# A change to a kernel

A Trainium2 kernel in Tile. Each change is traced through the code before it is run; then its result is given, and at the end why.

## The inputs

From the reference program:

~~~python
D_MODEL = 2048
BATCH = 1
SEQ = 256
DEPTH = 1
DEC_BATCH = 8
DEC_SEQ = 1
PAST_LEN = 2048
PAGE_SIZE = 128
D_A = 512
S5_GROUP = 16
G_A = D_A // S5_GROUP
P_A = 64
D_B = 512
H_B = 8
GM_CHUNK = 128
D_C = 1024
HD_C = 64
H_C = D_C // HD_C
N_C = 128
G_C = 2
K_C = 4
SSD_CHUNK = 128
D_XBC = D_C + 2 * G_C * N_C
D_FF = 5632
K_F = 3
N_IN = D_A + 2 * D_B + D_C + D_XBC + H_C + 3 * D_MODEL
EPS = 1e-6
kernel_name = "hybrid_s5_gmlp_ssd_convffn_step"
_first_inputs = setup_inputs
_narrow_inputs = setup_inputs
~~~

The reference program's inputs, by name, type and shape:

~~~text
x_prompt: float32 [1, 256, 2048]
x_sample: float32 [8, 1, 2048]
c_prompt: float32 [1, 2048]
c_sample: float32 [8, 2048]
state_s5_re: float32 [1, 8, 32, 64]
state_s5_im: float32 [1, 8, 32, 64]
state_ssm: float32 [1, 8, 16, 64, 128]
state_ssd_conv: float32 [1, 8, 3, 1536]
state_ffn_conv: float32 [1, 8, 2, 11264]
w_mod: float32 [1, 2048, 12288]
b_mod: float32 [1, 12288]
g_mix: float32 [1, 2048]
w_in: float32 [1, 2048, 10256]
s5_lam_re: float32 [1, 32, 64]
s5_lam_im: float32 [1, 32, 64]
s5_log_dt: float32 [1, 32]
s5_b_re: float32 [1, 32, 64, 16]
s5_b_im: float32 [1, 32, 64, 16]
s5_c_re: float32 [1, 32, 16, 64]
s5_c_im: float32 [1, 32, 16, 64]
s5_d: float32 [1, 512]
s5_w_glu: float32 [1, 512, 512]
gm_g_v: float32 [1, 512]
gm_w_s: float32 [1, 8, 128, 128]
gm_b_s: float32 [1, 8, 128]
ssd_conv_w: float32 [1, 4, 1536]
ssd_conv_b: float32 [1, 1536]
ssd_dt_bias: float32 [1, 16]
ssd_a_log: float32 [1, 16]
ssd_d: float32 [1, 16]
ssd_g_norm: float32 [1, 1024]
w_pa: float32 [1, 512, 2048]
w_pb: float32 [1, 512, 2048]
w_pc: float32 [1, 1024, 2048]
w_out: float32 [1, 2048, 2048]
g_ffn: float32 [1, 2048]
ffn_w_up: float32 [1, 2048, 11264]
ffn_conv_w: float32 [1, 3, 11264]
ffn_conv_b: float32 [1, 11264]
ffn_w_down: float32 [1, 5632, 2048]
g_final: float32 [2048]
~~~

## The kernel

This version passes the check below. Parts that the changes do not touch are left out, as marked.

~~~python
import math
from collections import deque
import numpy as np
import concourse.bass as bass
import concourse.tile as tile
from concourse import mybir
from concourse.masks import make_identity
F32 = mybir.dt.float32
F32R = mybir.dt.float32r
BF16 = mybir.dt.bfloat16
AF = mybir.ActivationFunctionType
ALU = mybir.AluOpType
AX = mybir.AxisListType
PSUM = bass.MemoryType.PSUM
DRAM = bass.MemoryType.DRAM
P = 128
D = 2048
KD = 16
NP = 256
NB = 8
T = NP + NB
NH = 16
NST = 16
EPS = 1e-6
AHEAD = 3
BRK = None
SHARED = ("w_pb", "w_ga", "w_pa", "w_z")
NFF = 44
NGA = 4
FFP = [(0, 24), (24, 20)]
KSTEPS = [(0, 2), (2, 2), (4, 4), (8, 4), (12, 4)]
PAR = [("b_mod", 96), ("g_mix", 16), ("g_ffn", 16), ("g_final", 16), ("lam_re", 16), ("lam_im", 16),
       ("log_dt", 16), ("s5_d", 4), ("g_v", 4), ("cw", 48), ("cb", 12), ("ssd_d", 8), ("g_norm", 8),
       ("ws00", 4), ("bs0", 4), ("fcw", 264), ("fcb", 88), ("dtb", 1), ("alog", 1)]
PAR_OFF = {}
# ... lines 36 to 39 left out
NPAR = _o
NPAR1 = 112
def _feat(a):
    return np.asarray(a).reshape(-1, P).T
def _pieces(w, kk):
    K, N = w.shape
    a = w.reshape(K // (P * kk), kk, P, N // 256, 256).transpose(3, 0, 2, 1, 4)
    return np.ascontiguousarray(a).reshape(-1, P, kk * 256)
DT = -1
def cuts(nk):
    n = 4 // nk
    out = [[DT]]
    for lo, hi in ((0, 6), (6, 12 + NGA)):
        out += [list(range(a, min(a + n, hi))) for a in range(lo, hi, n)]
    return out[1:] + out[:1]
def pack(i):
    f = lambda n: np.asarray(i[n])
    z32 = lambda *s: np.zeros(s, np.float32)
    A = {}
# ... lines 59 to 70 left out
    ua, ub, vb, z, xbc, dt, ga, gb, gc = np.split(
        wi, np.cumsum([512, 512, 512, 1024, 1536, 16, 2048, 2048]), axis=1)
# ... lines 73 to 93 left out
    st = lambda a: np.asarray(a).reshape(NST, P).T
    par = z32(P, NPAR)
    def put(n, a):
        o, w = PAR_OFF[n]
        par[: a.shape[0], o:o + w] = a
# ... lines 99 to 139 left out
OUTS = {"y": (4, P, 4 * T), "s5p": (P, 32), "s5s": (P, 256), "ssm_p": (P, 1024), "ssm_s": (8, P, 1024),
# ... lines 141 to 148 left out
    xt = o["xtail"].reshape(P, 12, 11).transpose(2, 1, 0).reshape(11, 1536)
# ... lines 150 to 160 left out
def build(tc, I, O):
    nc = tc.nc
    V, S, G, TE = nc.vector, nc.scalar, nc.gpsimd, nc.tensor
    from contextlib import ExitStack
    es = ExitStack()
    pool = lambda name, bufs, **kw: es.enter_context(tc.tile_pool(name=name, bufs=bufs, **kw))
    cst = pool("cst", 1)
    qp = pool("qp", 24)
    wp = pool("wp", 8)
    rp = pool("rp", 3)
    rm = pool("rm", 7)
    hp = pool("hp", 4)
    pg = pool("pg", 3, space=PSUM)
    pm = pool("pm", 2, space=PSUM)
    dr = pool("dr", 1, space=DRAM)
    uid = [0]
    def nm(s):
        uid[0] += 1
        return f"{s}{uid[0]}"
    def Q(name, dt=F32):
        return qp.tile([P, 4, T], dt, tag="q", name=nm(name))
    def Q1k(name, dt=F32):
        return qp.tile([P, 1024], dt, tag="q", name=nm(name))
    def RM(name):
        return rm.tile([P, 1024], F32, tag="rm", name=nm(name))
    def W(name, shape, dt=F32):
        return wp.tile(shape, dt, tag="w", name=nm(name))
    def PM(name):
        return pm.tile([P, 512], F32, tag="m", name=nm(name))
    def PG():
        return pg.tile([P, 2, 512], F32, tag="g", name=nm("pg"))
    def mult(o, a, b, e=V):
        e.tensor_tensor(o, a, b, op=ALU.mult)
    def add(o, a, b, e=V):
        e.tensor_tensor(o, a, b, op=ALU.add)
    def sub(o, a, b, e=V):
        e.tensor_tensor(o, a, b, op=ALU.subtract)
    def stt(o, a, s, b, op0, op1):
        V.scalar_tensor_tensor(o, a, s, b, op0=op0, op1=op1)
    def ts(o, a, s1, op0, s2=None, op1=None, e=V):
        if s2 is None:
            e.tensor_scalar(o, a, s1, None, op0=op0)
        else:
            e.tensor_scalar(o, a, s1, s2, op0=op0, op1=op1)
    def act(o, a, f, **kw):
        S.activation(o, a, f, **kw)
    def mm(o, l, r, start, stop, **kw):
        TE.matmul(o, l, r, start=start, stop=stop, skip_group_check=True, **kw)
    ident = cst.tile([P, P], F32, name="ident")
    make_identity(nc, ident)
    ones = cst.tile([P, P], F32, name="ones")
    V.memset(ones, 1.0)
    par = cst.tile([P, NPAR], F32, name="par")
    def pv(n, lo=0, hi=None):
        o, w = PAR_OFF[n]
        return par[:, o + lo:o + (w if hi is None else hi)]
    x = []
    for j in range(4):
        x.append(Q("x"))
        nc.sync.dma_start(x[j], I["x"][j])
    cT = W("cT", [P, KD, 9])
    nc.sync.dma_start(cT, I["c"])
    nc.sync.dma_start(par[:, :NPAR1], I["par"][:, :NPAR1])
    cs = cst.tile([P, KD, 32], F32, name="cs")
    V.memset(cs, 0.0)
    act(cs[:, :, :9], cT, AF.Silu)
    mod = cst.tile([P, 96, 9], F32, name="mod")
    def load_w(src, kk, n, e=V):
        raw = rp.tile([P, kk, n], F32, tag="raw", name=nm("raw"))
        nc.sync.dma_start(raw, src.rearrange("p (k n) -> p k n", k=kk))
        hi = hp.tile([P, kk, n], F32R, tag="hi", name=nm("hi"))
        act(hi, raw, AF.Copy)
        lo = hp.tile([P, kk, n], F32R, tag="lo", name=nm("lo"))
        sub(lo, raw, hi.bitcast(F32), e)
        return hi, lo
    ahead = deque()
    queue = deque()
    def prefetch(n=AHEAD):
        while queue and len(ahead) <= n:
            ahead.append(load_w(*queue.popleft()))
    def take():
        prefetch()
        return ahead.popleft()
    def gemm_piece(ps, w, X, k0, kk, nt, start, stop, c0=0):
        hi, lo = w
        for j in range(nt):
            c = slice(c0 + 128 * j, c0 + 128 * j + 128)
            for i in range(kk):
                xh, xl = X(k0 + i)
                o = ps[:, j, :T]
                mm(o, hi[:, i, c], xh, start and i == 0, False)
                mm(o, hi[:, i, c], xl, False, False)
                mm(o, lo[:, i, c], xh, False, stop and i == kk - 1)
    def rstd_of(ps, n, width=T):
        v = W("rv", [P, width])
        ts(v, ps, 1.0 / n, ALU.mult, EPS, ALU.add)
        y = W("ry", [P, width])
        act(y, v, AF.Sqrt)
        V.reciprocal(y, y)
        t = W("rt", [P, width])
        stt(t, y, -0.5, y, ALU.mult, ALU.mult)
        mult(t, t, v)
        r = W("rstd", [P, width])
        stt(r, t, 1.5, y, ALU.add, ALU.mult)
        return r
    def split(hi, lo, t):
        act(hi, t, AF.Copy)
        sub(lo, t, hi.bitcast(F32))
    mod_ps, mod_ev = {}, {}
    def mod_load(s_, nk, sec, i):
        raw = RM("rawm")
        nc.sync.dma_start(raw, I[f"w_m{s_}"][2 * nk * sec + i])
        return raw.rearrange("p (k n) -> p k n", k=8 // nk)
    def mod_part(sec, i, nk, raw):
        if i == 0:
            mod_ps[sec] = PM("mod")
        ps = mod_ps[sec]
        for j in range(8 // nk):
            k = 8 // nk * i + j
            c = k % 4
            mm(ps[32 * c:32 * c + 32, :128 * nk], cs[:, k, :], raw[:, j, :], k < 4, k >= KD - 4,
               tile_position=(0, 32 * c))
    def mod_fin(sec, k0, n):
        ps = mod_ps.pop(sec)
        ev = W("mev", [P, 512])
        act(ev[:, :n], ps[:, :n], AF.Copy)
        mod_ev[0] = ev
        pt = PM("modT")
        nt = n // 128
        for t in range(nt):
            TE.transpose(pt[:, 128 * t:128 * t + 128], ev[:, 128 * t:128 * t + 128], ident)
        f = 16 * sec + k0
        m = mod[:, f:f + nt, :]
        V.tensor_reduce(m, pt[:, :n].rearrange("p (t g c) -> p t c g", t=nt, g=4)[:, :, :9, :],
                        axis=AX.X, op=ALU.add)
        add(m, m, pv("b_mod", f, f + nt).unsqueeze(2).to_broadcast([P, nt, 9]))
    def mod_gen(s_, k0, nk, depth):
        pp = max(2, nk // 2)
# ... lines 299 to 312 left out
    def mod_sec(sec, depth=1, get=RM, kk=2):
        ps = None
        got = deque()
        ns = KD // kk
        for i in range(ns + depth + 1):
# ... lines 318 to 345 left out
            yield kk
    def modulate(k0, nk, xq, rstd, gname, s_sh, s_sc, hi, lo):
        sh = mod[:, 16 * s_sh + k0:16 * s_sh + k0 + nk, :]
        sc = mod[:, 16 * s_sc + k0:16 * s_sc + k0 + nk, :]
# ... lines 350 to 366 left out
    fill = deque()
    credit = [0.0]
    def pump(us):
        credit[0] += us
        while fill and credit[0] > 0:
# ... lines 372 to 377 left out
            except StopIteration:
                fill.popleft()
        if not fill:
            credit[0] = 0.0
    def finish(g):
        while g in fill:
            try:
                next(fill[0])
            except StopIteration:
                fill.popleft()
    mods = deque()
    mcredit = [0.0]
    def mpump(n):
        mcredit[0] += n
        while mods and mcredit[0] >= 1:
            try:
                mcredit[0] -= next(mods[0])
            except StopIteration:
                mods.popleft()
        if not mods:
            mcredit[0] = 0.0
    def mfinish(g):
        while g in mods:
            try:
                next(mods[0])
            except StopIteration:
                mods.popleft()
    rstd0 = cst.tile([P, T], F32, name="rstd0")
    def sum_tok(pt, sqs, first, last):
        for i, sq in enumerate(sqs):
            for b, t0 in enumerate((0, 128, T - 128)):
                mm(pt[:, b:b + 1], sq[:, t0:t0 + 128], ones[:, :1], first and i == 0 and b == 0,
                   last and i == len(sqs) - 1)
        return pt
    def rstd_tok(pt, PM=PM):
        w = W("rtk", [P, 4, 3])
        v, y, t, r = (w[:, i, :] for i in range(4))
        ts(v, pt[:, :3], 1.0 / D, ALU.mult, EPS, ALU.add)
        act(y, v, AF.Sqrt)
        V.reciprocal(y, y)
        stt(t, y, -0.5, y, ALU.mult, ALU.mult)
        mult(t, t, v)
        stt(r, t, 1.5, y, ALU.add, ALU.mult)
        dg = W("dg", [P, T])
        ts(dg[:, :128], ident, r[:, 0:1], ALU.mult)
        ts(dg[:, 128:NP], ident, r[:, 1:2], ALU.mult)
        ts(dg[:, NP:], ident[:, 120:128], r[:, 2:3], ALU.mult)
        ps = PM("rsb")
        mm(ps[:, :T], ones, dg, True, True)
        return ps[:, :T]
    def first_sq():
        sq = []
        for j in range(4):
            sq.append(Q("sq"))
            act(sq[j], x[j], AF.Square)
            if j:
                add(sq[0], sq[0], sq[j])
        h = sq[0][:, :2, :]
        add(h, h, sq[0][:, 2:, :])
        return [h[:, 0, :], h[:, 1, :]]
    def exp_acc(o, a, n):
        k = W("ek", [P, n])
        r = W("er", [P, n])
        M = 12582912.0
        ts(k, a, 1.4426950408889634, ALU.mult, M, ALU.add)
        ts(k, k, M, ALU.subtract)
        stt(r, k, -0.693359375, a, ALU.mult, ALU.add)
        stt(r, k, 2.12194440e-4, r, ALU.mult, ALU.add)
        p2 = W("ep", [P, n], BF16)
        act(p2, k, AF.Exp, scale=math.log(2.0))
# ... lines 448 to 452 left out
    s5sm = cst.tile([P, 4, 16], F32, name="s5sm")
    mag, th = s5sm[:, 0, :], s5sm[:, 1, :]
    dt5, tmp5 = s5sm[:, 2, :], s5sm[:, 3, :]
    trig = cst.tile([P, 2, 8, 16], F32, name="trig")
    h0s5 = cst.tile([P, 2, 16, NB], F32, name="h0s5")
    s5po = cst.tile([P, 2, 16], F32, name="s5po")
    tabs = {}
    s5t = {}
    def gen_s5_prep():
# ... lines 462 to 474 left out
        M = 12582912.0
# ... lines 476 to 500 left out
        a_r = cst.tile([P, 16], F32, name="a_r")
        a_i = cst.tile([P, 16], F32, name="a_i")
# ... lines 503 to 566 left out
    def gen_s5(ua):
        bbT, cT5 = s5t["bbT"], s5t["cT"]
        a_r, a_i = s5t["a"]
        hd = cst.tile([P, 2, 16, NB], F32, name="hds5")
        arb = a_r.unsqueeze(2).to_broadcast([P, 16, NB])
        aib = a_i.unsqueeze(2).to_broadcast([P, 16, NB])
        t = W("s5d", [P, 16, NB])
        mult(hd[:, 0], h0s5[:, 0], arb)
        mult(t, h0s5[:, 1], aib)
        sub(hd[:, 0], hd[:, 0], t)
        mult(hd[:, 1], h0s5[:, 1], arb)
        mult(t, h0s5[:, 0], aib)
        add(hd[:, 1], hd[:, 1], t)
        yield 1
        y = Q("s5y")
        pys, bus = {}, {}
        def read_in(p):
            u, o = divmod(2 * p, 4)
            bus[p] = []
            for r in range(2):
                pb = PG()
                for s in range(2):
                    k = 32 * (o + s)
                    mm(pb[:, s, :T], bbT[k:k + 32, r, u, :], ua[k:k + 32, u, :], True, True, tile_position=(k, 0))
                bu = W("s5b", [P, 2, T])
                act(bu, pb[:, :, :T], AF.Copy)
                bus[p].append(bu)
        def read_out(p):
            u, o = divmod(2 * p, 4)
            if o == 0:
                pys[u] = PM("s5py")
            hh = bus.pop(p)
            for r in range(2):
                for s in range(2):
                    k = 32 * (o + s)
                    mm(pys[u][k:k + 32, :T], cT5[:, r, 2 * p + s, :], hh[r][:, s, :], r == 0, r == 1,
                       tile_position=(0, k))
            if o == 2:
                stt(y[:, u, :], ua[:, u, :], pv("s5_d", u, u + 1), pys.pop(u)[:, :T], ALU.mult, ALU.add)
        v4 = lambda a: a[:, :, :NP].rearrange("p s (c t) -> p s c t", c=2)
        ini = cst.tile([P, 6, 2], F32, name="s5ini")
        read_in(0)
        for p in range(8):
            u, o = divmod(2 * p, 4)
            st = slice(2 * p, 2 * p + 2)
            C, Sn = (a[:, o:o + 2, :].unsqueeze(2).to_broadcast([P, 2, 2, 128]) for a in tabs[u])
            yield BRK
            br, bi = bus[p]
            gr, gi = (W(n, [P, 2, NP]) for n in ("s5gr", "s5gi"))
            mult(v4(gr), v4(br), Sn)
            mult(v4(gi), v4(bi), Sn)
            mult(v4(br), v4(br), C)
            mult(v4(bi), v4(bi), C)
            yield 2.4
            add(br[:, :, :NP], br[:, :, :NP], gi)
            sub(bi[:, :, :NP], bi[:, :, :NP], gr)
            for r, b in enumerate((br, bi)):
                add(hd[:, r, st, :], hd[:, r, st, :], b[:, :, NP:])
            yield 1.2
            for c in range(2):
                k = slice(128 * c, 128 * c + 128)
                if c:
                    er, ei = gr[:, :, 127], gi[:, :, 127]
                    cc, ss = trig[:, 0, 7, st], trig[:, 1, 7, st]
                    mult(ini[:, 0, :], ei, ss)
                    mult(ini[:, 1, :], ei, cc)
# ... lines 633 to 636 left out
                for s in range(2):
                    rb = mag[:, 2 * p + s:2 * p + s + 1].to_broadcast([P, 128])
                    for r, (b, g) in enumerate(((br, gr), (bi, gi))):
                        V.tensor_tensor_scan(g[:, s, k], rb, b[:, s, k], ini[:, 4 + r, s:s + 1] if c else 0.0,
                                             op0=ALU.mult, op1=ALU.add)
                yield 1.8
            if p:
                read_out(p - 1)
            if p < 7:
                read_in(p + 1)
            mult(v4(br), v4(gr), C)
            mult(v4(bi), v4(gi), C)
            mult(v4(gr), v4(gr), Sn)
            mult(v4(gi), v4(gi), Sn)
            yield 2.4
            sub(br[:, :, :NP], br[:, :, :NP], gi)
            add(bi[:, :, :NP], bi[:, :, :NP], gr)
            for r, b in enumerate((br, bi)):
                S.copy(b[:, :, NP:], hd[:, r, st, :])
                S.copy(s5po[:, r, st], b[:, :, NP - 1])
            yield 1.2
        yield BRK
        yield BRK
        read_out(7)
        yield 0.4
        nc.gpsimd.dma_start(O["s5s"], hd)
        nc.gpsimd.dma_start(O["s5p"], s5po)
        act(y, y, AF.Gelu_apprx_tanh)
        hi, lo = Q("s5h", F32R), Q("s5l", F32R)
        split(hi, lo, y)
        yield 1.2
        yield BRK
        oh, ol = Q("oah", F32R), Q("oal", F32R)
        oA["a"] = (oh, ol)
        for g in range(2):
            ps = PG()
            gemm_piece(ps, load_w(I["w_glu"][g], 4, 256), lambda k: (hi[:, k, :], lo[:, k, :]), 0, 4, 2, True, True)
            sg = W("glu", [P, 2, T])
            act(sg, ps[:, :, :T], AF.Sigmoid)
            c = slice(2 * g, 2 * g + 2)
            mult(sg, sg, y[:, c, :])
            split(oh[:, c, :], ol[:, c, :], sg)
            yield 2.5
            yield BRK
    def gen_gm(ub, vb):
        wsT = Q1k("wsT")
        nc.sync.dma_start(wsT, I["wsT"])
        w3 = wsT.rearrange("p (h i) -> p h i", h=8)
        G.affine_select(out=w3, in_=w3, compare_op=ALU.is_ge, fill=0.0, base=0,
                        pattern=[[0, 8], [1, 128]], channel_multiplier=-1)
        bs = W("bs", [P, 4, 128])
        nc.sync.dma_start(bs, I["bs"])
        act(vb, vb, AF.Gelu_apprx_tanh)
        act(ub, ub, AF.Gelu_apprx_tanh)
        ps = PM("vss")
        for k in range(0, 4, 2):
            sq = W("vsq", [P, 2, T])
            act(sq, vb[:, k:k + 2, :], AF.Square)
            yield BRK
            for j in range(2):
                mm(ps[:, :T], ones, sq[:, j, :], k + j == 0, k + j == 3)
        rs = rstd_of(ps[:, :T], 512)
        yield 2.5
        for k in range(4):
            stt(vb[:, k, :], vb[:, k, :], pv("g_v", k, k + 1), rs, ALU.mult, ALU.mult)
        nc.gpsimd.dma_start(O["vn"].rearrange("p (k b) -> p k b", k=4), vb[:, :, NP:])
        yield 1.4
        yield BRK
        d = W("gmd", [P, 4, NB])
        for k in range(4):
            ts(d[:, k, :], vb[:, k, NP:], pv("ws00", k, k + 1), ALU.mult, pv("bs0", k, k + 1), ALU.add)
        mult(ub[:, :, NP:], ub[:, :, NP:], d)
        for c in range(2):
            pt = PM("vT")
            for k in range(4):
                TE.transpose(pt[:, 128 * k:128 * k + 128], vb[:, k, 128 * c:128 * c + 128], ident)
            vT = W("vT", [P, 512])
            act(vT, pt, AF.Copy)
            yield BRK
            po = PM("gms")
            pov = po.rearrange("p (k i) -> p k i", k=4)
            for h in range(8):
                o = 64 * (h % 2)
                mm(pov[o:o + 64, h // 2, :], vT[:, 64 * h:64 * h + 64], w3[:, h, :], True, True,
                   tile_position=(0, o))
            yield BRK
            t = W("gmt", [P, 4, 128])
            add(t, pov, bs)
            u = ub[:, :, 128 * c:128 * c + 128]
            mult(u, u, t)
            yield 1.3
        oh, ol = Q("obh", F32R), Q("obl", F32R)
        oA["b"] = (oh, ol)
        split(oh, ol, ub)
        yield 1.2
    xsb = {}
    def gen_ssd(raws, dtr):
        scb = W("scb", [P, 12, 3, NB])
        nc.sync.dma_start(scb, I["scb"])
        nc.gpsimd.dma_start(O["scb_o"], scb)
        tail = W("xtail", [P, 12, 11])
        pre = W("pre", [P, 12, NB])
        t = W("pret", [P, 12, NB])
        cw = lambda k: pv("cw", 12 * k, 12 * k + 12)
        for k in range(3):
            wb = cw(k).unsqueeze(2).to_broadcast([P, 12, NB])
            mult(pre if k == 0 else t, scb[:, :, k, :], wb)
            if k:
                add(pre, pre, t)
        yield 1
        for i in range(3):
            V.tensor_copy(tail[:, 4 * i:4 * i + 4, :], raws[i][:, :, T - 11:])
            cv = Q("cv")
            xsb[i] = cv
            for j in range(4):
                f = 4 * i + j
                act(cv[:, j, :], raws[i][:, j, :], AF.Identity, bias=pv("cb", f, f + 1),
                    scale=pv("cw", 36 + f, 37 + f))
                for d in (1, 2, 3):
                    w = 12 * (3 - d) + f
                    stt(cv[:, j, d:NP], raws[i][:, j, 0:NP - d], pv("cw", w, w + 1), cv[:, j, d:NP],
                        ALU.mult, ALU.add)
                yield 1.1
            add(cv[:, :, NP:], cv[:, :, NP:], pre[:, 4 * i:4 * i + 4, :])
            act(cv, cv, AF.Silu)
        nc.gpsimd.dma_start(O["xtail"], tail)
        dt = cst.tile([16, T], F32, name="dt")
        X_ = W("dx", [16, T])
        ts(X_, dtr[:16, :], pv("dtb")[:16], ALU.add)
        e = W("de", [16, T])
        ts(e, X_, -1.0, ALU.mult)
        V.tensor_tensor(e, e, X_, op=ALU.min)
        act(e, e, AF.Exp)
        s = W("ds", [16, T])
        ts(s, e, 2.0, ALU.add)
        V.reciprocal(s, s)
        mult(s, s, e)
        s2 = W("ds2", [16, T])
        mult(s2, s, s)
        p = W("dp", [16, T])
        ts(p, s2, 1.0 / 17, ALU.mult)
        for k in (15, 13, 11, 9, 7, 5, 3):
            stt(p, p, 1.0 / k, s2, ALU.add, ALU.mult)
        stt(p, p, 1.0, s, ALU.add, ALU.mult)
        ts(X_, X_, 0.0, ALU.max)
        stt(dt, p, 2.0, X_, ALU.mult, ALU.add)
        yield 6
        na = cst.tile([16, 1], F32, name="na")
        act(na, pv("alog")[:16], AF.Exp)
        ts(na, na, -1.0, ALU.mult)
        da = W("da", [16, T])
        ts(da, dt, na, ALU.mult)
        csum = cst.tile([16, T], F32, name="csum")
        on = ones[:16, :]
        for c in range(2):
            k = slice(128 * c, 128 * c + 128)
            V.tensor_tensor_scan(csum[:, k], on, da[:, k], 0.0, op0=ALU.mult, op1=ALU.add)
        dd = cst.tile([16, 2, NB], F32, name="dd")
        V.tensor_copy(dd[:, 0, :], dt[:, NP:])
        act(dd[:, 1, :], da[:, NP:], AF.Exp)
        xsb["dd"] = dd
        yield BRK
        csd = dr.tile([2, 16, 128], F32, name="csd")
        nc.gpsimd.dma_start(csd.rearrange("c h t -> h c t"), csum[:, :NP].rearrange("h (c t) -> h c t", c=2))
        tk = cst.tile([P, 2, 2, 16], F32, name="tk")
        pt = PM("tk")
        for q_, a in enumerate((dt, csum)):
            for c in range(2):
                TE.transpose(pt[:, 32 * q_ + 16 * c:32 * q_ + 16 * c + 16], a[:, 128 * c:128 * c + 128],
                             ident[:16, :16])
        act(tk, pt[:, :64].rearrange("p (q c h) -> p q c h", q=2, c=2), AF.Copy)
        yield 2
        bc = xsb[2]
        yield BRK
        yield BRK
        Bt = W("Bt", [P, 2, 2, 128])
        CB = W("CB", [P, 2, 2, 128])
        cg = [(c, g, slice(128 * c, 128 * c + 128), slice(256 * c + 128 * g, 256 * c + 128 * g + 128))
              for c in range(2) for g in range(2)]
        pt = PM("Bt")
        for c, g, k, o in cg:
            TE.transpose(pt[:, o], bc[:, g, k], ident)
        yield BRK
        act(Bt, pt.rearrange("p (c g i) -> p c g i", c=2, g=2), AF.Copy)
        yield BRK
        pt = PM("CB")
        for c, g, k, o in cg:
            mm(pt[:, o], bc[:, g, k], bc[:, 2 + g, k], True, True)
        yield BRK
        act(CB, pt.rearrange("p (c g i) -> p c g i", c=2, g=2), AF.Copy)
        CBf = CB.rearrange("p c g i -> p (c g) i")
        G.affine_select(out=CBf, in_=CBf, compare_op=ALU.is_ge, fill=0.0, base=0,
                        pattern=[[0, 4], [1, 128]], channel_multiplier=-1)
        yv = [Q("yv"), Q("yv")]
        xsb["yv"] = yv
        hprev = Q1k("hprev")
        for c in range(2):
            k = slice(128 * c, 128 * c + 128)
            csb = []
            for g in range(2):
                b = Q1k("csb")
                nc.gpsimd.dma_start(b, csd[c, 8 * g:8 * g + 8, :].rearrange("h t -> (h t)").unsqueeze(0)
                                    .to_broadcast([P, 1024]))
                csb.append(b.rearrange("p (h t) -> p h t", h=8))
            de = W("de", [P, 2, 16])
            dtt, cst_ = tk[:, 0, c, :], tk[:, 1, c, :]
            for g in range(2):
                h = slice(8 * g, 8 * g + 8)
                sub(de[:, 0, h], csb[g][:, :, 127], cst_[:, h])
                V.tensor_copy(de[:, 1, h], csb[g][:, :, 127])
            act(de, de, AF.Exp)
            dw = W("dw", [P, 16])
            mult(dw, de[:, 0, :], dtt)
            for g in range(2):
                xdt, xw = W("xdt", [P, 512]), W("xw", [P, 512])
                pt = PM("xT")
                for j in range(4):
                    TE.transpose(pt[:, 128 * j:128 * j + 128], xsb[g][:, j, k], ident)
                pv3 = pt.rearrange("p (h q) -> p h q", h=8)
                hs = slice(8 * g, 8 * g + 8)
                mult(xdt.rearrange("p (h q) -> p h q", h=8), pv3,
                     dtt[:, hs].unsqueeze(2).to_broadcast([P, 8, 64]))
                mult(xw.rearrange("p (h q) -> p h q", h=8), pv3,
                     dw[:, hs].unsqueeze(2).to_broadcast([P, 8, 64]))
                yield 1.4
                py = PM("ypy")
                pyv = py.rearrange("p (t i) -> p t i", t=4)
                L = Q1k("L").rearrange("p (h i) -> p h i", h=8)
                for h in range(8):
                    hh = 8 * g + h
                    ts(L[:, h, :], csb[g][:, h, :], cst_[:, hh:hh + 1], ALU.subtract, 0.0, ALU.min)
                    if h % 4 == 3:
                        yield 0.8
                act(L, L, AF.Exp)
                mult(L, L, CB[:, c, g, :].unsqueeze(1).to_broadcast([P, 8, 128]))
                yield 1.2
                if c == 1:
                    act(csb[g], csb[g], AF.Exp)
                    mult(csb[g], csb[g], bc[:, 2 + g, k].unsqueeze(1).to_broadcast([P, 8, 128]))
                    yield 1.2
                yield BRK
                for h in range(8):
                    hh = 8 * g + h
                    o = 64 * (h % 2)
                    out = pyv[o:o + 64, h // 2, :]
                    mm(out, xdt[:, 64 * h:64 * h + 64], L[:, h, :], True, c == 0, tile_position=(0, o))
                    if c == 1:
                        mm(out, hprev[:, 64 * hh:64 * hh + 64], csb[g][:, h, :], False, True,
                           tile_position=(0, o))
                for j in range(4):
                    f = 4 * g + j
                    stt(yv[g][:, j, k], xsb[g][:, j, k], pv("ssd_d", f, f + 1), pyv[:, j, :],
                        ALU.mult, ALU.add)
                ph = PM("hst")
                mm(ph, Bt[:, c, g, :], xw, True, True)
                o = slice(512 * g, 512 * g + 512)
                if c == 0:
                    act(hprev[:, o], ph, AF.Copy)
                else:
                    h3 = hprev[:, o].rearrange("p (h q) -> p h q", h=8)
                    mult(h3, h3, de[:, 1, 8 * g:8 * g + 8].unsqueeze(2).to_broadcast([P, 8, 64]))
                    add(hprev[:, o], hprev[:, o], ph)
                    yield 1.2
                yield 1.2
        nc.gpsimd.dma_start(O["ssm_p"], hprev)
    def gen_ssd_dec():
        dd, bc, yv = xsb["dd"], xsb[2], xsb["yv"]
        E = Q1k("E")
        G.memset(E[:16, :], 1.0)
        G.affine_select(out=E[:16, :], in_=E[:16, :], compare_op=ALU.is_ge, fill=0.0, base=0,
                        pattern=[[1, 1024]], channel_multiplier=-64)
        G.affine_select(out=E[:16, :], in_=E[:16, :], compare_op=ALU.is_ge, fill=0.0, base=63,
                        pattern=[[-1, 1024]], channel_multiplier=64)
# ... lines 910 to 914 left out
        dx = cst.tile([P, 8, 2, NB], F32, name="dx")
        act(dx, pe[:, :128].rearrange("p (t a b) -> p t a b", t=8, a=2), AF.Copy)
        for hf in range(2):
            v = dx[:, 4 * hf:4 * hf + 4, 0, :]
            mult(v, v, xsb[hf][:, :, NP:])
        pt = PM("bcT")
        bcd = W("bcd", [P, 4, NB])
        V.tensor_copy(bcd, bc[:, :, NP:])
        TE.transpose(pt[:32, :128], bcd.rearrange("p a b -> p (a b)"), ident)
        bct = W("bct", [32, 128])
        act(bct, pt[:32, :128], AF.Copy)
        yield BRK
        bd = dr.tile([4, 1024], F32, name="bcd")
        nc.gpsimd.dma_start(bd.rearrange("x (b n) -> (x b) n", b=NB), bct)
        BC = []
        for xx in range(4):
            b = Q1k("BC")
            nc.gpsimd.dma_start(b, bd[xx:xx + 1, :].to_broadcast([P, 1024]))
            BC.append(b.rearrange("p (b n) -> p b n", b=NB))
        yd = cst.tile([P, 8, NB], F32, name="yd")
        yield 1.5
        yield BRK
        yield BRK
        yield BRK
        for t in range(8):
            g = t // 4
            h = RM("hst")
            nc.sync.dma_start(h, I["ssm0"][t])
            hv = h.rearrange("p (b n) -> p b n", b=NB)
            u = Q1k("hup")
            uv = u.rearrange("p (b n) -> p b n", b=NB)
            mult(uv, BC[g], dx[:, t, 0, :].unsqueeze(2).to_broadcast([P, NB, 128]), e=G)
            for b in range(NB):
                stt(hv[:, b, :], hv[:, b, :], dx[:, t, 1, b:b + 1], uv[:, b, :], ALU.mult, ALU.add)
                if b == 3:
                    yield 0.8
            nc.gpsimd.dma_start(O["ssm_s"][t], h)
            yield 0.8
            mult(uv, hv, BC[2 + g])
            yield 1.2
            V.tensor_reduce(yd[:, t, :], uv, axis=AX.X, op=ALU.add)
            yield 1.2
        for hf in range(2):
            dec = yv[hf][:, :, NP:]
            mult(dec, xsb[hf][:, :, NP:], pv("ssd_d", 4 * hf, 4 * hf + 4).unsqueeze(2).to_broadcast([P, 4, NB]))
            add(dec, dec, yd[:, 4 * hf:4 * hf + 4, :])
        yield 0.5
    def gen_ssd_out(z):
        yv = xsb["yv"]
        ps = PM("css")
        for hf in range(2):
            mult(yv[hf], yv[hf], z[hf])
            yield 1.2
            sq = Q("csq")
            act(sq, yv[hf], AF.Square)
            yield BRK
            for j in range(4):
                mm(ps[:, :T], ones, sq[:, j, :], hf == 0 and j == 0, hf == 1 and j == 3)
        rs = rstd_of(ps[:, :T], 1024)
        yield 2
        oh, ol = [], []
        for hf in range(2):
            a, b = Q("och", F32R), Q("ocl", F32R)
            oh.append(a)
            ol.append(b)
            for j in range(4):
                f = 4 * hf + j
                stt(yv[hf][:, j, :], yv[hf][:, j, :], pv("g_norm", f, f + 1), rs, ALU.mult, ALU.mult)
            split(a, b, yv[hf])
            yield 2.6
        oA["c"] = (oh, ol)
    XH, XL, acc = [], [], []
    Xk = lambda k: (XH[k // 4][:, k % 4, :], XL[k // 4][:, k % 4, :])
    acc_dt = cst.tile([P, T], F32, name="accdt")
    for s_, (k0, nk) in enumerate(KSTEPS):
        o = 0
        for i, gs in enumerate(cuts(nk)):
            n = 128 if gs == [DT] else 256 * len(gs)
            e = G if (i % 2 == 1 if nk == 1 else i % 3 == 1 and nk == 2) else V
            queue.append((I[f"w_a{s_}"][o:o + P * nk * n].rearrange("(p n) -> p n", p=P), nk, n, e))
            o += P * nk * n
    LEAD = 3
    def lead_order(n):
        m = KD // 4
        return [g * m + q for q in range(m) for g in range(LEAD)] + list(range(LEAD * m, n))
    def stream(name, nk):
        for i in lead_order(I[name].shape[0]) if name == "w_up0" else range(I[name].shape[0]):
            e = G if i % 2 == 1 and name in SHARED else V
            queue.append((I[name][i], nk, 256, e))
    for name in ("w_gb", "w_pb", "w_ga", "w_pa", "w_z", "w_gc", "w_pc", "w_out", "w_up0", "w_down0", "w_up1", "w_down1"):
        stream(name, 4)
    def DEPTH(s_):
        nk = KSTEPS[s_][1]
        return 4 * nk if s_ == 0 else (4, 4, 1)[nk // 2]
    def step_mods(s_):
        k0, nk = KSTEPS[s_]
        return mod_gen(s_, k0, nk, DEPTH(s_))
    def step_h(s_):
        k0, nk = KSTEPS[s_]
        q = k0 // 4
        if q == len(XH):
            XH.append(Q("xh", F32R))
            XL.append(Q("xl", F32R))
        with tc.high_priority():
            modulate(k0, nk, x[q], rstd0, "g_mix", 0, 1, XH[q], XL[q])
# ... lines 1020 to 1022 left out
    def warm(n, src=None):
        for _ in range(n):
            if src is None:
                mm(wps[:, 0, :256], wsrc[:, :128], wsrc, True, True)
            else:
                mm(wps[:32, 0, :256], ident[:, :32], src, True, True)
# ... lines 1029 to 1049 left out
    NS = len(KSTEPS)
# ... lines 1051 to 1089 left out
    MS = (1, RM, 2) if 2 == 2 else (2, RM, 1)
    mgt, msh, msf, mgf = mod_sec(2, *MS), mod_sec(3, *MS), mod_sec(4, *MS), mod_sec(5, 5, Q1k, 1)
    mods.extend([mgt, msh, msf])
    def project(name, X, nk, ngr, epi, pace, mpace=0.0, lead=0):
        npc = nk // 4
        if lead:
            pss = [PG() for _ in range(lead)]
            for p_ in range(npc):
                for g in range(lead):
                    gemm_piece(pss[g], take(), X, 4 * p_, 4, 2, p_ == 0, p_ == npc - 1)
                    mpump(mpace)
                    if p_ == npc - 1:
                        epi(g, pss[g][:, :, :T])
        for g in range(lead, ngr):
            ps = PG()
            for p_ in range(npc):
                gemm_piece(ps, take(), X, 4 * p_, 4, 2, p_ == 0, p_ == npc - 1)
                pump(pace)
                mpump(mpace)
            epi(g, ps[:, :, :T])
    def gates(name, pace, mp, sl=(), ngr=8):
        sl = list(sl)
        def epi(g, src):
            if g % 2 == 0:
                sl.append(Q("gate"))
            act(sl[-1][:, 2 * (g % 2):2 * (g % 2) + 2, :], src, AF.Sigmoid)
        project(name, Xk, KD, ngr, epi, pace, mp)
        return sl
    g_s5, g_gm = gen_s5(acc[3]), gen_gm(acc[5], acc[4])
    g_ssd = gen_ssd(acc[:3], acc_dt)
    fill.extend([g_gm, g_s5, g_ssd])
    PACE = 2.2
    gb = gates("w_gb", PACE, 0.5, acc[6:], 8 - NGA)
    finish(g_gm)
    obh, obl = oA["b"]
    def epi_b(g, src):
        v = gb[g // 2][:, 2 * (g % 2):2 * (g % 2) + 2, :]
        mult(v, v, src)
    project("w_pb", lambda k: (obh[:, k, :], obl[:, k, :]), 4, 8, epi_b, PACE, 0.5)
    ga = gates("w_ga", PACE, 0.5)
    finish(g_s5)
    oah, oal = oA["a"]
    def epi_a(g, src):
        c = slice(2 * (g % 2), 2 * (g % 2) + 2)
        v = ga[g // 2][:, c, :]
        mult(v, v, src)
        add(gb[g // 2][:, c, :], gb[g // 2][:, c, :], v)
    project("w_pa", lambda k: (oah[:, k, :], oal[:, k, :]), 4, 8, epi_a, PACE, 0.5)
    zs = []
    def epi_z(g, src):
        if g % 2 == 0:
            zs.append(Q("z"))
        act(zs[-1][:, 2 * (g % 2):2 * (g % 2) + 2, :], src, AF.Silu)
    project("w_z", Xk, KD, 4, epi_z, PACE, 0.5)
    finish(g_ssd)
    g_sd = gen_ssd_dec()
    g_so = gen_ssd_out(zs)
    fill.extend([g_sd, g_so])
    gc = gates("w_gc", 1.6, 0.0)
    finish(g_so)
    och, ocl = oA["c"]
    MH = [Q("mh", F32R) for _ in range(4)]
    ML = [Q("ml", F32R) for _ in range(4)]
    def epi_c(g, src):
        c = slice(2 * (g % 2), 2 * (g % 2) + 2)
        v, s = gc[g // 2][:, c, :], gb[g // 2][:, c, :]
        mult(v, v, src)
        add(v, v, s)
        split(MH[g // 2][:, c, :], ML[g // 2][:, c, :], v)
# ... lines 1159 to 1161 left out
    for j in range(4):
        nc.sync.dma_start(x1[j], I["x"][j])
    def residual(g, src, xt, s_gt, ssq, scale=None):
        c0 = 2 * (g % 2)
        v = xt[g // 2]
# ... lines 1167 to 1196 left out
    def epi_o(g, src):
        if g == 5:
            mods.append(mgf)
        residual(g, src, x1, 2, ssq1)
# ... lines 1201 to 1206 left out
    HH = [Q("hh", F32R) for _ in range(4)]
    HL = [Q("hl", F32R) for _ in range(4)]
# ... lines 1209 to 1211 left out
    AH, AL = {}, {}
# ... lines 1213 to 1246 left out
        def epi_d(g, src):
            residual(g, src, x1, 5, ssq2 if last else None, "g_final" if last else None)
        project(f"w_down{part}",
                lambda k: (AH[(k + p0) // 4][:, k % 4, :], AL[(k + p0) // 4][:, k % 4, :]), np_, 8, epi_d, 0)
    rs = rstd_tok(sst[0])
    def final(q, js, r, e):
        v = x1[q][:, js, :]
        n = v.shape[1]
        mult(v, v, r.unsqueeze(1).to_broadcast([P, n, T]), e=e)
        nc.sync.dma_start(O["y"][q].rearrange("p (j t) -> p j t", j=4)[:, js, :], v)
# ... lines 1257 to 1269 left out
def kernel(**inputs):
    import concourse.bacc as _bacc
    from concourse.bass_utils import run_bass_kernel_spmd as _run
    A = pack(inputs)
    nc = _bacc.Bacc("TRN2", target_bir_lowering=False, num_devices=1)
    I = {n: nc.dram_tensor(f"in_{n}", a.shape, mybir.dt.from_np(a.dtype), kind="ExternalInput").ap()
         for n, a in A.items()}
    O = {n: nc.dram_tensor(f"out_{n}", s, F32, kind="ExternalOutput").ap() for n, s in OUTS.items()}
    with tile.TileContext(nc) as tc:
        build(tc, I, O)
    r = _run(nc, [{f"in_{n}": a for n, a in A.items()}], core_ids=[0])
    return unpack({n: r.results[0][f"out_{n}"] for n in O})
~~~

## The check

Each version is built for the chip and then run in the instruction-level simulator with its race detector on. The run must end, and the outputs must be finite and agree with the reference within bounds. A version can fail by a data race, a semaphore race, a deadlock, NaN or inf, wrong values, a read of memory that it has not written, or a refusal by the build. The simulator fills memory that was never written with NaN and refuses most reads of bytes that still belong to an earlier tile. Tile gives a tile its slot at its first write; tiles of one tag take their slots in the order in which the code first writes them, while other ready work may be reordered; a deadlock over slots is found when the kernel is built. The race detector takes semaphore waits and drains, with what follows from them, as order. Queue order serves between TensorE's matmuls and transposes, except in the row-tile case below; on another engine it does not order a compute instruction's write after an earlier compute instruction's read, whatever the distance. It also counts as data races, when nothing orders them, two engines on one PSUM bank and 32-partition quadrant, reads included; two matmuls from different row tiles of one tiling mode into one bank and quadrant; and two Pool instructions in which different Q7 cores both read or both write the same 16 partitions, the cores being counted from each operand's start partition. A wait on an engine's compute instruction covers its earlier compute instructions. Most reads of SBUF or PSUM bytes last written under another tensor's name are refused, padding included.

## Change 1, to the kernel above

~~~diff
--- before.py
+++ after.py
@@ -210,6 +210,9 @@
     make_identity(nc, ident)
     ones = cst.tile([P, P], F32, name="ones")
     V.memset(ones, 1.0)
+    tri = cst.tile([P, P], F32, name="tri")
+    G.affine_select(out=tri, in_=ones, compare_op=ALU.is_ge, fill=0.0, base=0,
+                    pattern=[[1, 128]], channel_multiplier=-1)
     par = cst.tile([P, NPAR], F32, name="par")
     def pv(n, lo=0, hi=None):
         o, w = PAR_OFF[n]
@@ -251,18 +254,6 @@
                 mm(o, hi[:, i, c], xh, start and i == 0, False)
                 mm(o, hi[:, i, c], xl, False, False)
                 mm(o, lo[:, i, c], xh, False, stop and i == kk - 1)
-    def rstd_of(ps, n, width=T):
-        v = W("rv", [P, width])
-        ts(v, ps, 1.0 / n, ALU.mult, EPS, ALU.add)
-        y = W("ry", [P, width])
-        act(y, v, AF.Sqrt)
-        V.reciprocal(y, y)
-        t = W("rt", [P, width])
-        stt(t, y, -0.5, y, ALU.mult, ALU.mult)
-        mult(t, t, v)
-        r = W("rstd", [P, width])
-        stt(r, t, 1.5, y, ALU.add, ALU.mult)
-        return r
     def split(hi, lo, t):
         act(hi, t, AF.Copy)
         sub(lo, t, hi.bitcast(F32))
@@ -409,10 +400,10 @@
                 mm(pt[:, b:b + 1], sq[:, t0:t0 + 128], ones[:, :1], first and i == 0 and b == 0,
                    last and i == len(sqs) - 1)
         return pt
-    def rstd_tok(pt, PM=PM):
+    def rstd_tok(pt, PM=PM, n=D):
         w = W("rtk", [P, 4, 3])
         v, y, t, r = (w[:, i, :] for i in range(4))
-        ts(v, pt[:, :3], 1.0 / D, ALU.mult, EPS, ALU.add)
+        ts(v, pt[:, :3], 1.0 / n, ALU.mult, EPS, ALU.add)
         act(y, v, AF.Sqrt)
         V.reciprocal(y, y)
         stt(t, y, -0.5, y, ALU.mult, ALU.mult)
@@ -596,6 +587,10 @@
             if o == 0:
                 pys[u] = PM("s5py")
             hh = bus.pop(p)
+            st = slice(2 * p, 2 * p + 2)
+            for r in range(2):
+                S.copy(hh[r][:, :, NP:], hd[:, r, st, :])
+                S.copy(s5po[:, r, st], hh[r][:, :, NP - 1])
             for r in range(2):
                 for s in range(2):
                     k = 32 * (o + s)
@@ -651,9 +646,6 @@
             yield 2.4
             sub(br[:, :, :NP], br[:, :, :NP], gi)
             add(bi[:, :, :NP], bi[:, :, :NP], gr)
-            for r, b in enumerate((br, bi)):
-                S.copy(b[:, :, NP:], hd[:, r, st, :])
-                S.copy(s5po[:, r, st], b[:, :, NP - 1])
             yield 1.2
         yield BRK
         yield BRK
@@ -688,19 +680,26 @@
         nc.sync.dma_start(bs, I["bs"])
         act(vb, vb, AF.Gelu_apprx_tanh)
         act(ub, ub, AF.Gelu_apprx_tanh)
-        ps = PM("vss")
+        sq = []
         for k in range(0, 4, 2):
-            sq = W("vsq", [P, 2, T])
-            act(sq, vb[:, k:k + 2, :], AF.Square)
-            yield BRK
-            for j in range(2):
-                mm(ps[:, :T], ones, sq[:, j, :], k + j == 0, k + j == 3)
-        rs = rstd_of(ps[:, :T], 512)
-        yield 2.5
+            sq.append(W("vsq", [P, 2, T]))
+            act(sq[-1], vb[:, k:k + 2, :], AF.Square)
+        add(sq[0], sq[0], sq[1])
+        s0 = sq[0][:, 0, :]
+        add(s0, s0, sq[0][:, 1, :])
+        yield 1.2
+        yield BRK
+        pt = sum_tok(PM("vss"), [s0], True, True)
+        yield BRK
+        ps = rstd_tok(pt, n=512)
+        rs = W("rstd", [P, T])
+        act(rs, ps, AF.Copy)
+        yield 2
         for k in range(4):
             stt(vb[:, k, :], vb[:, k, :], pv("g_v", k, k + 1), rs, ALU.mult, ALU.mult)
         nc.gpsimd.dma_start(O["vn"].rearrange("p (k b) -> p k b", k=4), vb[:, :, NP:])
         yield 1.4
+        yield BRK
         yield BRK
         d = W("gmd", [P, 4, NB])
         for k in range(4):
@@ -730,7 +729,61 @@
         split(oh, ol, ub)
         yield 1.2
     xsb = {}
-    def gen_ssd(raws, dtr):
+    def gen_dt(dtr):
+        na = W("na", [16, 128])
+        act(na[:, :1], pv("alog")[:16], AF.Exp)
+        ts(na, ones[:16, :], na[:, :1], ALU.mult, -1.0, ALU.mult)
+        X_ = W("dx", [16, T])
+        act(X_, dtr[:16, :], AF.Identity, bias=pv("dtb")[:16])
+        yield BRK
+        pt = PM("dtT")
+        for c, t0 in enumerate((0, 128, T - 128)):
+            TE.transpose(pt[:, 16 * c:16 * c + 16], X_[:, t0:t0 + 128], ident[:16, :16])
+        mm(pt[:, 48:64], na, ident[:16, :16], True, True)
+        xt = W("dxt", [P, 64])
+        act(xt, pt[:, :64], AF.Copy)
+        yield 0.5
+        yield BRK
+        x_, nb = xt[:, :48], xt[:, 48:]
+        tk = cst.tile([P, 5, 16], F32, name="tk")
+        dt = tk[:, :3, :].rearrange("p c h -> p (c h)")
+        w = W("dsp", [P, 5, 48])
+        e, s, s2, p, da = (w[:, i, :] for i in range(5))
+        ts(e, x_, -1.0, ALU.mult)
+        V.tensor_tensor(e, e, x_, op=ALU.min)
+        act(e, e, AF.Exp)
+        ts(s, e, 2.0, ALU.add)
+        V.reciprocal(s, s)
+        mult(s, s, e)
+        mult(s2, s, s)
+        ts(p, s2, 1.0 / 17, ALU.mult)
+        for k in (15, 13, 11, 9, 7, 5, 3):
+            stt(p, p, 1.0 / k, s2, ALU.add, ALU.mult)
+        stt(p, p, 1.0, s, ALU.add, ALU.mult)
+        ts(x_, x_, 0.0, ALU.max)
+        stt(dt, p, 2.0, x_, ALU.mult, ALU.add)
+        mult(da.rearrange("p (c h) -> p c h", c=3), tk[:, :3, :], nb.unsqueeze(1).to_broadcast([P, 3, 16]))
+        yield 3.5
+        yield BRK
+        yield BRK
+        pt = PM("dtc")
+        mm(pt[:, :32], tri, da[:, :32], True, True)
+        for i, v in enumerate((dt, da)):
+            mm(pt[:16, 32 + 8 * i:40 + 8 * i], v[:, 32:], ident[:, 120:], True, True)
+        for c in range(2):
+            mm(pt[:16, 128 + 128 * c:256 + 128 * c], da[:, 16 * c:16 * c + 16], tri, True, True)
+        yield BRK
+        act(tk[:, 3:, :], pt[:, :32].rearrange("p (c h) -> p c h", c=2), AF.Copy)
+        csum = W("csum", [16, NP])
+        act(csum, pt[:16, 128:384], AF.Copy)
+        dd = cst.tile([16, 2, NB], F32, name="dd")
+        act(dd[:, 0, :], pt[:16, 32:40], AF.Copy)
+        act(dd[:, 1, :], pt[:16, 40:48], AF.Exp)
+        csd = dr.tile([2, 16, 128], F32, name="csd")
+        nc.gpsimd.dma_start(csd.rearrange("c h t -> h c t"), csum.rearrange("h (c t) -> h c t", c=2))
+        xsb.update(tk=tk, csd=csd, dd=dd)
+        yield 0.3
+    def gen_ssd(raws):
         scb = W("scb", [P, 12, 3, NB])
         nc.sync.dma_start(scb, I["scb"])
         nc.gpsimd.dma_start(O["scb_o"], scb)
@@ -760,52 +813,7 @@
             add(cv[:, :, NP:], cv[:, :, NP:], pre[:, 4 * i:4 * i + 4, :])
             act(cv, cv, AF.Silu)
         nc.gpsimd.dma_start(O["xtail"], tail)
-        dt = cst.tile([16, T], F32, name="dt")
-        X_ = W("dx", [16, T])
-        ts(X_, dtr[:16, :], pv("dtb")[:16], ALU.add)
-        e = W("de", [16, T])
-        ts(e, X_, -1.0, ALU.mult)
-        V.tensor_tensor(e, e, X_, op=ALU.min)
-        act(e, e, AF.Exp)
-        s = W("ds", [16, T])
-        ts(s, e, 2.0, ALU.add)
-        V.reciprocal(s, s)
-        mult(s, s, e)
-        s2 = W("ds2", [16, T])
-        mult(s2, s, s)
-        p = W("dp", [16, T])
-        ts(p, s2, 1.0 / 17, ALU.mult)
-        for k in (15, 13, 11, 9, 7, 5, 3):
-            stt(p, p, 1.0 / k, s2, ALU.add, ALU.mult)
-        stt(p, p, 1.0, s, ALU.add, ALU.mult)
-        ts(X_, X_, 0.0, ALU.max)
-        stt(dt, p, 2.0, X_, ALU.mult, ALU.add)
-        yield 6
-        na = cst.tile([16, 1], F32, name="na")
-        act(na, pv("alog")[:16], AF.Exp)
-        ts(na, na, -1.0, ALU.mult)
-        da = W("da", [16, T])
-        ts(da, dt, na, ALU.mult)
-        csum = cst.tile([16, T], F32, name="csum")
-        on = ones[:16, :]
-        for c in range(2):
-            k = slice(128 * c, 128 * c + 128)
-            V.tensor_tensor_scan(csum[:, k], on, da[:, k], 0.0, op0=ALU.mult, op1=ALU.add)
-        dd = cst.tile([16, 2, NB], F32, name="dd")
-        V.tensor_copy(dd[:, 0, :], dt[:, NP:])
-        act(dd[:, 1, :], da[:, NP:], AF.Exp)
-        xsb["dd"] = dd
-        yield BRK
-        csd = dr.tile([2, 16, 128], F32, name="csd")
-        nc.gpsimd.dma_start(csd.rearrange("c h t -> h c t"), csum[:, :NP].rearrange("h (c t) -> h c t", c=2))
-        tk = cst.tile([P, 2, 2, 16], F32, name="tk")
-        pt = PM("tk")
-        for q_, a in enumerate((dt, csum)):
-            for c in range(2):
-                TE.transpose(pt[:, 32 * q_ + 16 * c:32 * q_ + 16 * c + 16], a[:, 128 * c:128 * c + 128],
-                             ident[:16, :16])
-        act(tk, pt[:, :64].rearrange("p (q c h) -> p q c h", q=2, c=2), AF.Copy)
-        yield 2
+        tk, csd = xsb["tk"], xsb["csd"]
         bc = xsb[2]
         yield BRK
         yield BRK
@@ -839,7 +847,7 @@
                                     .to_broadcast([P, 1024]))
                 csb.append(b.rearrange("p (h t) -> p h t", h=8))
             de = W("de", [P, 2, 16])
-            dtt, cst_ = tk[:, 0, c, :], tk[:, 1, c, :]
+            dtt, cst_ = tk[:, c, :], tk[:, 3 + c, :]
             for g in range(2):
                 h = slice(8 * g, 8 * g + 8)
                 sub(de[:, 0, h], csb[g][:, :, 127], cst_[:, h])
@@ -864,10 +872,10 @@
                 L = Q1k("L").rearrange("p (h i) -> p h i", h=8)
                 for h in range(8):
                     hh = 8 * g + h
-                    ts(L[:, h, :], csb[g][:, h, :], cst_[:, hh:hh + 1], ALU.subtract, 0.0, ALU.min)
+                    act(L[:, h, :], csb[g][:, h, :], AF.Relu, bias=cst_[:, hh:hh + 1], scale=-1.0)
                     if h % 4 == 3:
-                        yield 0.8
-                act(L, L, AF.Exp)
+                        yield 0.4
+                act(L, L, AF.Exp, scale=-1.0)
                 mult(L, L, CB[:, c, g, :].unsqueeze(1).to_broadcast([P, 8, 128]))
                 yield 1.2
                 if c == 1:
@@ -943,11 +951,13 @@
             hv = h.rearrange("p (b n) -> p b n", b=NB)
             u = Q1k("hup")
             uv = u.rearrange("p (b n) -> p b n", b=NB)
-            mult(uv, BC[g], dx[:, t, 0, :].unsqueeze(2).to_broadcast([P, NB, 128]), e=G)
-            for b in range(NB):
-                stt(hv[:, b, :], hv[:, b, :], dx[:, t, 1, b:b + 1], uv[:, b, :], ALU.mult, ALU.add)
-                if b == 3:
-                    yield 0.8
+            for q_, (o_, i_) in enumerate(((uv, BC[g]), (hv, hv))):
+                for b in range(NB):
+                    act(o_[:, b, :], i_[:, b, :], AF.Copy, scale=dx[:, t, q_, b:b + 1])
+                    if b % 4 == 3:
+                        yield 0.3
+            yield BRK
+            add(hv, hv, uv)
             nc.gpsimd.dma_start(O["ssm_s"][t], h)
             yield 0.8
             mult(uv, hv, BC[2 + g])
@@ -961,16 +971,24 @@
         yield 0.5
     def gen_ssd_out(z):
         yv = xsb["yv"]
-        ps = PM("css")
+        sq = []
         for hf in range(2):
             mult(yv[hf], yv[hf], z[hf])
             yield 1.2
-            sq = Q("csq")
-            act(sq, yv[hf], AF.Square)
-            yield BRK
-            for j in range(4):
-                mm(ps[:, :T], ones, sq[:, j, :], hf == 0 and j == 0, hf == 1 and j == 3)
-        rs = rstd_of(ps[:, :T], 1024)
+            sq.append(Q("csq"))
+            act(sq[hf], yv[hf], AF.Square)
+        add(sq[0], sq[0], sq[1])
+        s2 = sq[0][:, :2, :]
+        add(s2, s2, sq[0][:, 2:, :])
+        s1 = s2[:, 0, :]
+        add(s1, s1, s2[:, 1, :])
+        yield 2.4
+        yield BRK
+        pt = sum_tok(PM("css"), [s1], True, True)
+        yield BRK
+        ps = rstd_tok(pt, n=1024)
+        rs = W("rstd", [P, T])
+        act(rs, ps, AF.Copy)
         yield 2
         oh, ol = [], []
         for hf in range(2):
@@ -1116,8 +1134,8 @@
         project(name, Xk, KD, ngr, epi, pace, mp)
         return sl
     g_s5, g_gm = gen_s5(acc[3]), gen_gm(acc[5], acc[4])
-    g_ssd = gen_ssd(acc[:3], acc_dt)
-    fill.extend([g_gm, g_s5, g_ssd])
+    g_ssd = gen_ssd(acc[:3])
+    fill.extend([gen_dt(acc_dt), g_gm, g_s5, g_ssd])
     PACE = 2.2
     gb = gates("w_gb", PACE, 0.5, acc[6:], 8 - NGA)
     finish(g_gm)
~~~

### Trace

1. The diff, hunk by hunk.
   - `tri`: a new cst tile, filled by a Pool `affine_select` from `ones`.
   - `rstd_of` is deleted; `rstd_tok` gains `n=D`.
   - `read_out` takes over the `hd` and `s5po` copies from the end of the p loop.
   - `gen_gm`: squares summed on V, then `sum_tok`, `rstd_tok(n=512)` and a copy to `rs`.
   - New `gen_dt` (W tiles na, dx, dxt, dsp, csum; cst tk and dd; PM dtT and dtc; DRAM csd). The old block leaves `gen_ssd`.
   - `gen_ssd`: tk indices; L by Relu and Exp on S.
   - `gen_ssd_dec`: S scalings, then one V add.
   - `gen_ssd_out`: two `csq` tiles, `sum_tok`, `rstd_tok(n=1024)`.
   - `fill.extend([gen_dt(acc_dt), g_gm, g_s5, g_ssd])`.

2. `tri`. The affine value is `-p + j`, kept where it is >= 0, so tri[k,i] = 1 for i >= k. `ones` is written by `V.memset` just above, and Tile orders the read across engines. All operands start at partition 0, so each Q7 core works on its own 16 partitions; the neighbouring `make_identity` writes another tile. Space: +512 B, while cst loses dt (1056 B), csum (1056 B) and na, and tk grows by 64 B. The total shrinks.

3. Is `rstd_of` still called? Both printed callers are replaced. The left-out lines cannot be examined; the printed final norm uses `rstd_tok`.

4. `sum_tok` on one [P,264] square. b = 0, 1, 2 take tokens 0..127, 128..255 and 136..263 into columns 0, 1, 2. Only b = 0 has start, which clears the bank's bits; columns 1 and 2 then find clear bits and overwrite, as the Trainium skill's PSUM page states. `rstd_tok` reads exactly `pt[:, :3]`. In `dg`, the last 8 columns use `ident[:,120:128]` with r column 2: partition 120 is token 256. `ones` times `dg` broadcasts r over the partitions. For gm, squares over 4 blocks are summed by two adds and then over partitions, with n = 512. For ssd, 8 blocks are summed by three adds (hf, halves, last pair), with n = 1024. Both agree with the old sums.

5. PM has two slots. Can vss, rsb and an open "mod" block each other? With mod and vss live, rsb waits for vss, whose last reader is the `ts` at the head of `rstd_tok`; that `ts` needs no PM slot. If modT comes between, it waits for mod, released by the copy into `ev`. dtT and dtc are each released by copies that depend only on matmuls already written. No cycle is found.

6. `gen_dt`, first part. `ts(na, ones[:16,:], na[:, :1], ALU.mult, -1.0, ALU.mult)` writes over its own pointer scalar. Does column 0 change the scalar midway? The skill's scalar-operand page says a pointer scalar is converted on load and broadcast per partition, so the value is taken ahead of the stream; na becomes -exp(alog) in all 128 columns. X_ is dtr plus the dtb bias, [16,264]. The `par` half past column 112 is loaded in a left-out line; `g_v` and `ws00` come from that same half in `gen_gm`.

7. dtT. Transposes of [16,128] fill columns 0..47; `mm(pt[:, 48:64], na, ident[:16,:16], ...)` gives nb[token,h] = -exp(alog[h]). All have K = 16 from partition 0, hence one row tile and queue order. Nothing accumulates, so clearing bits is harmless. `act(xt, pt[:, :64])` reads only written columns.

8. The softplus chain is the old one over [P,48]: e = exp(min(-x,x)), the series in s2, plus max(x,0). Every slice of `w` is written before being read. `dt` is the view tk[:, :3]; da = dt times nb broadcast over 3 chunks. The shapes [P,3,16] agree.

9. dtc. `mm(pt[:, :32], tri, da[:, :32])` gives the inclusive sum for c = 0, 1. For i = 0, 1, columns 32..39 and 40..47 on 16 partitions hold v[120+b, 32+h], the eight decode tokens. Columns 128..255 and 256..383 hold the transposed sums, lhsT [128,16] and rhs [128,128]. All have K = 128. Starts clear bits only, not earlier data. Reads take `[:, :32]`, `[:16, 128:384]`, `[:16, 32:40]` and `[:16, 40:48]`, all written. csd is [2,16,128] as before; `dd` keeps its shape and meaning.

10. Who writes `xsb["tk"]` before `gen_ssd` reads it? Printed `finish` always drives `fill[0]`, and gen_dt stands first, so it is exhausted before g_ssd starts. Its W tiles number five, each with readers that follow directly; eight slots suffice.

11. S5. In `read_out(p-1)`, called in trip p, hh's rotation `sub`/`add` was written at the end of trip p-1, and hd[:, st] was summed early in that trip. For p = 1 st is 0..1; for the last call p = 7 it is 14..15, before the `s5s` and `s5p` DMAs. The matmuls follow the copies. Live W tiles: two s5b pairs plus gr and gi, six; hh is released before `read_in(p+1)` needs new ones. No slot cycle.

12. `gen_ssd`. Relu(-csb + cst_) then Exp with scale -1 equals exp(min(csb - cst_, 0)). The bias is a [P,1] fp32 column. `dtt = tk[:, c, :]` and `cst_ = tk[:, 3 + c, :]` match gen_dt's layout.

13. `gen_ssd_dec`. q_ = 0: uv[b] = BC[g][b] times dx[t,0,b]; q_ = 1: hv[b] scaled in place by dx[t,1,b]; the add completes the old formula. Is Copy with a [P,1] scale legal? The skill's ScalarE pages give scale as an immediate or a per-partition pointer whichever table is read, though Copy has its own operand handling. Nothing printed refuses it; some doubt remains.

14. `gen_ssd_out` Q slots: XH and XL 8, gb 4, gc up to 4, zs 2, yv 2, csq 2, so 22 of 24. The csq tiles end at `sum_tok`, before och and ocl (4) arrive: 20 + 4 = 24, with zs already done by then. The `rs` tile is a W tile written from PSUM before use.

15. Weighing. No order, value or slot fault was found. The riskiest new access is gen_dt's dtc bank, where several starts share a bank; it is closed by start clearing bits only and by each matmul being single. Remaining doubt: the Copy scale pointer and a hidden `rstd_of` caller. The forecast is a pass.

Verdict before the run: it passes the check (chance of passing: 82 in 100).

### Result

The version deadlocked.

~~~text
DeadlockException: Deadlock detected!
Tile obl575_3890 (needed by I-3892, InstTensorTensor from kernel.py::197) is waiting for a slot of tag 'q' of pool 'qp' (bufs=24); all of that tag's slots are held by acc103_636, acc53_350, acc59_385, acc67_424, acc75_463, acc90_557, acc96_592, bbT361_2217, cbd380_2353, gate500_3377, gate550_3719, obh574_3889, tab410_2531, tab415_2608, tab420_2685, tab425_2762, xh167_985, xh263_1593, xh36_299, xh381_2356, xl168_986, xl264_1594, xl37_300, xl382_2357.
Tile hi588_3949 (needed by I-3950, InstActivation from kernel.py::206) is waiting for a slot of tag 'hi' of pool 'hp' (bufs=4); all of that tag's slots are held by hi557_3763, hi567_3819, hi571_3858, hi578_3897.
Tile pg600_4040 (needed by I-4047, InstMatmult from kernel.py::208) is waiting for a slot of tag 'g' of pool 'pg' (bufs=3); all of that tag's slots are held by pg576_3894, pg586_3946, pg596_4000.
Tile raw605_4083 (needed by I-4084, InstDMACopy from kernel.py::233) is waiting for a slot of tag 'raw' of pool 'rp' (bufs=3); all of that tag's slots are held by raw587_3947, raw597_4001, raw601_4041.
Tile raws753_5221 (needed by I-5222, InstDMACopy from kernel.py::313) is waiting for a slot of tag 'rm' of pool 'rm' (bufs=7); all of that tag's slots are held by raws725_5037, raws726_5039, raws727_5041, raws728_5043, raws750_5215, raws751_5217, raws752_5219.
If the tiles on a line above must be live at the same time, raise bufs= for their tag or give some of them another tag.
  line 1296, in kernel: with tile.TileContext(nc) as tc:
~~~

## Trying a fix

obl575 needs a 25th q slot. Held: eight xh/xl, seven acc, four tab, bbT361, cbd380, gate500, gate550, obh574. `split` waits for obl575 and alone frees `ub`. The change puts `gen_dt`, with five BRK yields, ahead of `g_gm`; gate550 is thus written before obl575. The hi, pg, raw and rm lines likely follow. A repair must bring `split` forward; placing `gen_dt` after `g_s5` also spares the S5 tables' slots and still precedes `g_ssd`. `gen_ssd_dec`: xh/xl 8, gb 4, zs 2, yv 2, xsb 2, BC 4 make 22; each trip takes a new hup. The loop likely reaches trip 3 after the second w_gc gate: 25, while BC[0] awaits trip 3; but the two xsb tiles can come free without it. With one hup for all trips, no later trip needs a new q slot.

~~~diff
--- before.py
+++ after.py
@@ -945,4 +945,6 @@
         yield BRK
         yield BRK
+        u = Q1k("hup")
+        uv = u.rearrange("p (b n) -> p b n", b=NB)
         for t in range(8):
             g = t // 4
@@ -950,6 +952,4 @@
             nc.sync.dma_start(h, I["ssm0"][t])
             hv = h.rearrange("p (b n) -> p b n", b=NB)
-            u = Q1k("hup")
-            uv = u.rearrange("p (b n) -> p b n", b=NB)
             for q_, (o_, i_) in enumerate(((uv, BC[g]), (hv, hv))):
                 for b in range(NB):
@@ -1136,5 +1136,5 @@
     g_s5, g_gm = gen_s5(acc[3]), gen_gm(acc[5], acc[4])
     g_ssd = gen_ssd(acc[:3])
-    fill.extend([gen_dt(acc_dt), g_gm, g_s5, g_ssd])
+    fill.extend([g_gm, g_s5, gen_dt(acc_dt), g_ssd])
     PACE = 2.2
     gb = gates("w_gb", PACE, 0.5, acc[6:], 8 - NGA)
~~~

With `g_gm` first, `split` should come before the second w_gb gate: 22 slots plus obh and obl make 24, and `ub` then frees one. `gen_dt` still fills `xsb` before `gen_ssd` reads it. The single hup is taken before the second w_gc gate; that gate can wait for BC[0], since no later trip needs a new q slot. Tile orders its reuse. The left-out body of `pump` keeps some doubt, but a pass is more likely. Chance of passing: 80 in 100.

The patched version passed the check.

The run confirms that the patched version passes; it was not run on a chip. Moving `gen_dt` cures the slot cycle; what it gives up is `gen_dt`'s early place among the fillers. The "must" in "A repair must bring `split` forward" is too strong: the message also names more `bufs` or another tag, and neither was tried. The hup hunk was tested only together with it: a fault for it to guard against was shown by no run. It also orders more than the shown fault needs, giving up the overlap of one trip's scaling into `uv` with the previous trip's last reads.

## Why change 1 failed

A tile takes its slot at its first write, and tiles of one tag take theirs in written order; both come from the check's text. When a tile finds every slot of its tag held, one of them must therefore come free through instructions that do not themselves wait for that tile.

Before the change `g_gm` was first in `fill`, so the `split` that frees `ub` likely came before the second `w_gb` gate; that order is inferred from the version's passing.

On a chip. The build stops while the instructions are being ordered, so no program exists and nothing reaches a chip.

The trace in hindsight. No step counted `q` at the end of `gen_gm`. Step 10 came closest: "gen_dt stands first, so it is exhausted before g_ssd starts." It used the new place in `fill` only to show that `tk` is written in time and counted only W slots. It did not ask what delaying `g_gm` costs.

The printed code gave a warning. `gates("w_gb", PACE, 0.5, acc[6:], 8 - NGA)` runs while `g_gm` is being pumped, and `sl.append(Q("gate"))` takes `q` slots between its yields. The S5 tables and part of the `acc` tiles' making are in left-out lines, so the full count needed the message; but the new BRK yields already pointed to a possible delay of `oh, ol = Q("obh", F32R), Q("obl", F32R)` past the second gate.

Step 14 did count `q`, but only for `gen_ssd_out`; the message does not bear on its total. Step 15's conclusion, "No order, value or slot fault was found", missed the slot fault that the build reports. For tag `q` it rested on that one count; steps 5, 10 and 11 looked only at PM and W slots. The patched version keeps the `csq` sums as the change wrote them, and passes.

To carry over. When a change puts a generator ahead of others, or adds yields, in a fill queue pumped between matmul groups, recount each shared tag at the delayed generator's later first writes, with the main stream's tiles already written. Where every slot is held, check whether each is freed only by the waiting instruction or by one that must come after it; if one can come free without it, there is no deadlock there.
